# A change to a kernel

A Trainium2 kernel in Tile. Each change is traced through the code before it is run; then its result is given, and at the end why.

## The inputs

From the reference program:

~~~python
D_MODEL = 1024
BATCH = 1
SEQ = 256
DEPTH = 1
CHUNK = 64
Q_BLOCK = 128
MLA_HEADS = 8
Q_LORA = 384
KV_LORA = 256
NOPE_DIM = 64
ROPE_DIM = 32
V_DIM = 64
ROPE_THETA = 10000.0
POOL_WIDTH = 512
POOL_WINDOWS = (2, 4, 8, 16)
N_POOL_GROUPS = len(POOL_WINDOWS)
POOL_GROUP_DIM = POOL_WIDTH // N_POOL_GROUPS
MEM_LEN = 256
MEM_HEADS = 4
MEM_HEAD_DIM = D_MODEL // MEM_HEADS
N_GROUPS = 4
EXPERTS_PER_GROUP = 8
N_EXPERTS = N_GROUPS * EXPERTS_PER_GROUP
EXPERT_FF = 256
TOP_K = 2
EPS = 1e-6
IN_SPLITS = tuple(int(v) for v in np.cumsum([Q_LORA, KV_LORA, ROPE_DIM, POOL_WIDTH, D_MODEL]))
IN_COLS = Q_LORA + KV_LORA + ROPE_DIM + POOL_WIDTH + 2 * D_MODEL
DEPTH_2 = 2
GRID_W = 64
HEAD_DIM = 64
A_Q_HEADS = 8
A_KV_HEADS = 2
A_GROUP = A_Q_HEADS // A_KV_HEADS
B_HEADS = 4
B_V_DIM = 2 * HEAD_DIM
A_WIDTH = A_Q_HEADS * HEAD_DIM
B_WIDTH = B_HEADS * B_V_DIM
A_Q_COLS = A_Q_HEADS * HEAD_DIM
A_KV_COLS = A_KV_HEADS * HEAD_DIM
B_QK_COLS = 2 * B_HEADS * HEAD_DIM
N_BRANCH = 2
def setup_inputs(seed=0):
    out = dict(first_inputs(seed))
    for name, value in second_inputs(seed + 1).items():
        if name != "x":
            out[name + "_2"] = value
    return out
def setup_inputs(seed=0):
    import zlib
    import numpy as np
    out = dict(_drawn_inputs(seed))
    spreads = {}
    factors = {'mix_norm_g': 4.214,
     'q_norm_g': 8.0,
     'kv_norm_g': 7.362,
     'xattn_norm_g': 8.0,
     'mem_norm_g': 7.152,
     'b_router_group': 8.0,
     'b_router_expert': 4.045,
     'final_norm_g': 3.037,
     'ada_b_2': 4.83,
     'norm_g_2': 7.346,
     'qk_g_2': 8.0,
     'lam_p_2': 3.19,
     'subln_g_2': 38.707,
     'b_gate_2': 51.074,
     'final_g_2': 8.304}
    for name, (base, spread) in spreads.items():
        noise = np.random.default_rng([zlib.crc32(name.encode()), seed]).standard_normal(out[name].shape)
        drawn = base * np.exp(spread * noise) if base else spread * noise
        out[name] = __import__('jax').numpy.asarray(drawn.astype(out[name].dtype))
    for name, factor in factors.items():
        out[name] = (out[name] * factor).astype(out[name].dtype)
    return out
~~~

## The kernel

This version passes the check below. Parts that the changes do not touch are left out, as marked.

~~~python
import math
from contextlib import ExitStack
import numpy as np
import concourse.bass as bass
import concourse.tile as tile
from concourse import mybir
from concourse.bass import ds
F32 = mybir.dt.float32
F32R = mybir.dt.float32r
I32 = mybir.dt.int32
AF = mybir.ActivationFunctionType
ALU = mybir.AluOpType
AX = mybir.AxisListType
PSUM = bass.MemoryType.PSUM
P = 128
D = 1024
S = 256
NT = 2
KD = D // P
# ... lines 20 to 22 left out
FB = 256
NFB = FF // FB
DEPTH2 = 2
CAP = 32
MIX_S4 = 8
MIX_PT = 8
NGRP = 8
EPG = 4
OVER = 3
PIECE = 1024
N_RAW = 4
N_MORE = 11
N_HI = 8
# ... lines 36 to 40 left out
def _constants():
# ... lines 42 to 48 left out
    before = np.broadcast_to(np.tri(8, 8, -1, dtype=np.float32), (P, 8, 8))
# ... lines 50 to 62 left out
    for g, w in enumerate((2, 4, 8, 16)):
        cnt = np.minimum(t + 1, w).astype(np.float32)
        ok = (t[:, None] <= t[None, :]) & (t[:, None] > t[None, :] - w)
# ... lines 66 to 73 left out
    rows = S // 64
    row = np.repeat(np.arange(rows), 64) - rows // 2
# ... lines 76 to 100 left out
_ROWS = [
# ... lines 102 to 120 left out
ROW_OFF, NROW = _offsets([(n, w) for n, w, _ in _ROWS])
ROW_W = {n: w for n, w, _ in _ROWS}
class Piece:
    __slots__ = ("key", "kind", "n", "src", "off", "raw", "hi", "lo", "tag", "t_load", "t_hi", "place")
    def __init__(self, key, kind, n, src):
        self.key, self.kind, self.n, self.src = key, kind, n, src
        self.off = self.raw = self.hi = self.lo = self.tag = None
        self.t_load = self.t_hi = -LAG
# ... lines 129 to 131 left out
        raw = self.place[0][0] if self.tag is None else self.raw
        return raw[:, i * 512:(i + 1) * 512]
class Stream:
    def __init__(self, K, order):
        self.K = K
        self.rec = order is None
        self.order = [] if order is None else order
        self.pos = self.i_dma = self.i_hi = self.i_lo = self.clock = 0
        self.live = {"raw": 0, "hi": 0, "lo": 0, "more": 0}
        self.cap = {"raw": N_RAW, "hi": N_HI, "lo": N_HI, "more": N_MORE}
        self.more = None
        self.more_end = -1
        self.hold = self.hold_hi = math.inf
        self.extra = []
        self.deferred = []
        self.ada_done = {}
    def _load(self, p, tag):
        K = self.K
# ... lines 150 to 163 left out
    def _hi(self, p):
        K = self.K
        self.live["hi"] += 1
        p.t_hi = self.clock
        p.hi = K.wpool.tile([P, PIECE], F32R, name="whi", tag="hi", bufs=N_HI)
        for sl in self._halves(p):
            K.nc.scalar.activation(p.hi[:, sl], p.raw[:, sl], AF.Copy)
    def _lo(self, p):
        K = self.K
        self.live["lo"] += 1
        p.lo = K.wpool.tile([P, PIECE], F32R, name="wlo", tag="lo", bufs=N_HI)
        for sl in self._halves(p):
            K.nc.vector.tensor_sub(p.lo[:, sl], p.raw[:, sl], p.hi[:, sl].bitcast(F32))
        self.live[p.tag] -= 1
        p.raw = None
# ... lines 179 to 181 left out
        order, live, cap = self.order, self.live, dict(self.cap, raw=raw)
# ... lines 183 to 271 left out
    def _ada(self, p):
        _, l, m, i = p.key
        self.K.ada_piece(l, m, i, p.raw)
        self.live[p.tag] -= 1
        p.raw = None
# ... lines 277 to 294 left out
def plan(order):
# ... lines 296 to 306 left out
    at = []
# ... lines 308 to 318 left out
    for x, n in enumerate(ADA_N):
        lo, hi = first + phase.index(x) + (12 if x == 0 else 0), first + len(phase) - phase[::-1].index(x)
# ... lines 321 to 328 left out
        at[i] = (cap, at[i][1])
# ... lines 330 to 339 left out
class Kernel:
    def __init__(self, ctx, tc, aps, order):
        self.tc, self.nc, self.a = tc, tc.nc, aps
        self.ctx = ctx
        e = ctx.enter_context
        self.cpool = e(tc.tile_pool(name="cpool", bufs=1))
        self.wpool = e(tc.tile_pool(name="wpool", bufs=1))
        self.dram = e(tc.tile_pool(name="dram", bufs=1, space=bass.MemoryType.DRAM))
        self.psum = e(tc.tile_pool(name="psum", bufs=1, space=PSUM))
        self.S = Stream(self, order)
        self._filler, self._filled = [], 0
        self._later = []
# ... lines 352 to 357 left out
    def ct(self, shape, dt=F32, name="c", tag=None, bufs=1):
        return self.cpool.tile(shape, dt, name=name, tag=tag or name, bufs=bufs)
    def ps(self, tag, name="ps"):
        bufs = {"acc": 4, "mm": 2, "tr": 2}[tag]
        return self.psum.tile([P, 512], F32, name=name, tag=tag, bufs=bufs)
    def load(self, dst, src):
        self.tc.keep_in_program_order(self.nc.scalar.dma_start(dst, src))
    def row(self, dst, name, off=0, n=None, pin=True):
        n = ROW_W[name] if n is None else n
        r = self.a["rows"]
        (self.load if pin else self.nc.scalar.dma_start)(dst, bass.AP(tensor=r.tensor, offset=r.offset + ROW_OFF[name] + off,
                                              ap=[[0, P], [1, n]]))
# ... lines 370 to 377 left out
    def tr(self, out, in_):
        k = in_.shape[0]
        self.nc.tensor.transpose(out, in_, self.ident[:k, :k])
    def rsqrt(self, y, v, t, scale, n=1):
        V = self.nc.vector
# ... lines 383 to 398 left out
    def warm(self, n, after=None, tag="mm"):
# ... lines 400 to 410 left out
        return self.cpool.tile([P, 16], F32, name=name, tag="small", bufs=24)[:, :n]
    def ss(self, dst, src, scale=1.0):
# ... lines 413 to 415 left out
        return self.cpool.tile([P, 16], F32, name="stat", tag="small", bufs=24)
    def rstd(self, st, width, two=True):
        V = self.nc.vector
# ... lines 419 to 424 left out
    def split_T(self, hi, lo, src, gain=None):
        A, V = self.nc.scalar, self.nc.vector
# ... lines 427 to 432 left out
    def transpose_split(self, hi, lo, src, kts, t, k0=0):
        for b in range(0, kts, 4):
            n = min(4, kts - b)
            o = self.ps("tr")
# ... lines 437 to 456 left out
    def dense(self, name, hi, lo, kt, width, src, evac, cb=512, tag="acc", outer=None, mid=None, pre=None, post=None):
# ... lines 458 to 462 left out
        for gi, (blocks, out) in enumerate(groups):
# ... lines 464 to 471 left out
            for si, (t, (b, n, g, gn)) in enumerate(steps):
# ... lines 473 to 480 left out
                for k in range(gn):
                    sk = (slice(None), g + k, slice(t * P, (t + 1) * P))
                    self.mm3(o, hi[sk], lo[sk], p.hi[:, k * n:(k + 1) * n], p.lo[:, k * n:(k + 1) * n],
                             g + k == 0, g + k == kt - 1)
                if last and post is not None and si == len(steps) - 2:
# ... lines 486 to 492 left out
                if gi == 0 and mid is not None and t == 0 and (b, n, g, gn) == parts[-2]:
                    mid()
                self.tick()
                if si < len(steps) - 1:
                    yield False
            yield True
    def run(self, gen):
        for _ in gen:
# ... lines 501 to 512 left out
    def c_load(self, q):
        self.c_row = self.ct([P, D], name="c_row", tag="adaacc", bufs=2)
        c = self.a["c_row"]
        c = bass.AP(tensor=c.tensor, offset=c.offset, ap=[[0, P], [1, D]])
        self.tc.keep_in_program_order(q.dma_start(self.c_row, c))
    def c_silu(self):
        for sl in (slice(0, 512), slice(512, D)):
            self.nc.scalar.activation(self.c_row[:, sl], self.c_row[:, sl], AF.Silu)
    def ada_piece(self, l, m, i, raw):
        if i == 0:
            self.ada_accs[(l, m)] = self.ct([P, KD], name="acolt", tag="acol", bufs=7)
        r = self.ada_accs[(l, m)][:, i:i + 1]
        part = self.small(1, "apart")
        junk = self.ct([P, 512], mybir.dt.bfloat16, name="ajunk")
        for sl, acc, out in ((slice(0, 512), self.gcol("ada_b", (l * 9 + m) * 8 + i), part), (slice(512, D), part, r)):
            self.nc.vector.tensor_tensor_reduce(out=junk, in0=raw[:, sl], in1=self.c_row[:, sl], scale=1.0, scalar=acc,
                                                op0=ALU.mult, op1=ALU.add, accum_out=out)
    def ada_finish(self, l, m):
        nc = self.nc
        r = self.ada_accs.pop((l, m))
        if m % 3 == 1:
            g = self.gcol("norm_g", (l * 3 + m // 3) * 8, 8)
            nc.vector.scalar_tensor_tensor(r, r, 1.0, g, op0=ALU.add, op1=ALU.mult)
        elif m % 3 == 2:
            d = self.dram.tile([D], F32, name="gate", tag="gate", bufs=2)
            col, r = r, self.ct([P, D], name="growt", tag="grow", bufs=3)
            nc.gpsimd.dma_start(d.rearrange("(k p) -> p k", p=P), col)
            nc.gpsimd.dma_start(r, d.unsqueeze(0).to_broadcast([P, D]))
# ... lines 541 to 554 stand in the diff
        r = self.ct([P, D], name="growt", tag="grow", bufs=3)
        self.row(r, name, pin=pin)
        return r
    def build(self):
        nc = self.nc
        a = self.a
        A = nc.scalar
        self.h = [self.ct([P, D], name=f"h{t}") for t in range(NT)]
        self.cst = self.ct([P, 256], name="cst")
        self.ident, self.ones = self.cst[:, 0:128], self.cst[:, 128:256]
        self.cols = self.ct([P, NCOL], name="cols")
        self.xh = self.ct([P, KD, S], F32R, name="xh")
        self.xl = self.ct([P, KD, S], F32R, name="xl")
        self.ada_accs = {}
        self.zero = self.ct([P, P], mybir.dt.bfloat16, name="zero")
# ... lines 570 to 575 left out
        self.S.pump(raw=2)
        nc.sync.dma_start(self.h[1], a["x"][P:2 * P, :])
        A.dma_start(self.ones, a["ones"])
# ... lines 579 to 585 left out
    def phase(self, name):
        return self.tc.tile_pool(name=name, bufs=1, reuse_waits="tile")
    def mixer(self, nrm):
        nc, a = self.nc, self.a
        A, V, T = nc.scalar, nc.vector, nc.tensor
        nxt = None
        with self.phase("mix1") as pool:
            def s4(shape, dt=F32, name="s4"):
                return pool.tile(shape, dt, name=name, tag="s4", bufs=12)
            def pt(shape, name="pt"):
                return pool.tile(shape, F32, name=name, tag="pt", bufs=4)
            kvrow = pt([P, 256], "kvrow")
            qrow = pt([P, 384], "qrow")
            self.row(kvrow, "kv_norm_g")
            self.row(qrow, "q_norm_g")
            pos = self.ct([P, 2], I32, name="pos")
            invf = self.ct([P, 16], name="invf")
            self.load(pos, a["pos"])
            self.load(invf, a["invf"])
            cs = self.ct([P, 2, 2, 16], name="cs")
            rs = nrm.rs
            def tables():
                posf = self.small(2)
                V.tensor_copy(posf, pos)
                ang = self.ct([P, 2, 16], name="ang")
                for t in range(NT):
                    V.tensor_scalar(ang[:, t], invf, posf[:, t: t + 1], None, op0=ALU.mult)
                kk = self.ct([P, 2, 16], name="kk")
# ... lines 614 to 617 left out
                for j, quarter in ((0, 0.25), (1, 0.0)):
                    V.tensor_scalar(kk, ang, float(np.float32(0.5 / math.pi)), quarter, op0=ALU.mult, op1=ALU.add)
                    V.tensor_scalar(kk, kk, 12582912.0, None, op0=ALU.add)
                    V.tensor_scalar(kk, kk, -12582912.0, None, op0=ALU.add)
                    r = cs[:, j]
                    V.scalar_tensor_tensor(r, kk, -float(c1), ang, op0=ALU.mult, op1=ALU.add)
# ... lines 624 to 694 left out
            for gp in range(2):
                o = self.ps("acc")
                for j in range(2):
                    gi = 2 * gp + j
# ... lines 699 to 716 left out
            def pool_y():
                for gp in range(2):
                    o = self.ps("acc")
                    for j in range(2):
                        gi = 2 * gp + j
                        T.matmul(o[:, j * S:(j + 1) * S], lhsT=pw[:, gi, :], rhs=dT[:, gi, :], start=True, stop=True)
                    for j in range(2):
                        gi = 2 * gp + j
# ... lines 725 to 742 left out
                        o = self.ps("tr")
# ... lines 744 to 780 left out
                    o = self.ps("tr")
# ... lines 782 to 791 left out
                ov = self.ps("tr")
# ... lines 793 to 827 left out
    def cross(self, nrm, pool):
        nc, a = self.nc, self.a
        A, V, T = nc.scalar, nc.vector, nc.tensor
        def s8(shape, dt=F32, name="s8"):
            return pool.tile(shape, dt, name=name, tag="s8", bufs=6)
        def pt(shape, name="pt"):
            return pool.tile(shape, F32, name=name, tag="pt", bufs=5)
# ... lines 835 to 840 left out
        rs = nrm.rs
# ... lines 842 to 851 left out
            o = self.ps("tr")
# ... lines 853 to 901 left out
            o = self.ps("tr")
# ... lines 903 to 908 left out
            ov = self.ps("tr")
# ... lines 910 to 920 left out
        nxt.wr = m[:, n:n + KD * 36].rearrange("p (k n) -> p k n", k=KD)
# ... lines 922 to 933 left out
        def xo_get(q, b):
            wo[q, b] = self.S.get(("w_xo", q, b), "S", PIECE,
                                  lambda i: _kp(i["w_xo"][0][q * 256:(q + 1) * 256, b * 512:(b + 1) * 512]))
        def part(t, b, kh, o):
            for q in (2 * kh, 2 * kh + 1):
# ... lines 939 to 941 left out
                for k in range(2):
                    kt = 2 * q + k
                    sk = (slice(None), kt, slice(t * P, (t + 1) * P))
                    sl = slice(k * 512, (k + 1) * 512)
                    self.mm3(o, self.xh[sk], self.xl[sk], p.hi[:, sl], p.lo[:, sl], kt == 0, kt == KD - 1)
                if t == 1:
                    self.S.done(p)
        def oT(hp, t):
            o = self.ps("tr")
# ... lines 951 to 953 left out
            sl = (slice(None), slice(4 * hp, 4 * hp + 4), slice(t * P, (t + 1) * P))
            self.split_T(self.xh[sl], self.xl[sl], o.rearrange("p (k c) -> p k c", k=4))
        p = scores(1, 0)
        oT(0, 0)
        acc = [self.ps("acc", "xo") for _ in range(2)]
# ... lines 959 to 980 left out
    def moe(self, nrm, pool):
        nc, a, S_ = self.nc, self.a, self.S
        A, V, T = nc.scalar, nc.vector, nc.tensor
        E = 32
        def one(shape, dt=F32, name="m", bufs=1):
            return pool.tile(shape, dt, name=name, tag=name, bufs=bufs)
        def x8(shape, dt=F32, name="x8"):
            return pool.tile(shape, dt, name=name, tag="s8", bufs=6)
        def pt(shape, name):
            return pool.tile(shape, F32, name=name, tag="pt", bufs=5)
        cst, wr, br = nrm.cst, nrm.wr, nrm.br
        tri, iota = cst[:, 0:128], cst[:, 128:128 + CAP]
        down = cst[:, 128 + CAP + 256:128 + CAP + 264]
# ... lines 994 to 1013 stand in the diff
        rts = [one([P, 120], name="rt", bufs=2) for _ in range(NT)]
        def route(t):
            lgo = self.ps("mm")
            for b in range(2):
                o = self.ps("tr")
# ... lines 1019 to 1027 stand in the diff
            ex, rank = (w[:, o:o + 32].rearrange("p (g e) -> p g e", g=4) for o in (56, 80 + 8))
            lx = lg[:, 4:36].rearrange("p (g e) -> p g e", g=4)
            cmp = self.ct([P, 512], mybir.dt.bfloat16, name="ajunk")
            ge, gt = (cmp[:, o:o + 256].rearrange("p (g a b) -> p g a b", g=4, a=8) for o in (0, 256))
            V.scalar_tensor_tensor(lg, lgo[:, :36], rs[t], br, op0=ALU.mult, op1=ALU.add)
            mine, other = (lx.unsqueeze(n).to_broadcast([P, 4, 8, 8]) for n in (3, 2))
            V.tensor_tensor(ge, other, mine, op=ALU.is_ge)
            V.tensor_tensor(gt, other, mine, op=ALU.is_gt)
            V.tensor_tensor(ge, ge, before.unsqueeze(1).to_broadcast([P, 4, 8, 8]), op=ALU.mult)
# ... lines 1037 to 1047 left out
            V.tensor_reduce(gm, lx, axis=AX.X, op=ALU.max)
            V.tensor_tensor(ex, lx, gm.unsqueeze(2).to_broadcast([P, 4, 8]), op=ALU.subtract)
            A.activation(ex, ex, AF.Exp)
            V.tensor_tensor(ex, ex, m_t.bitcast(F32), op=ALU.mult)
            V.tensor_reduce(sc[:, 4:5], ex, axis=AX.XY, op=ALU.add)
            V.tensor_tensor(sc[:, 5:6], sc[:, 4:5], sc[:, 2:3], op=ALU.mult)
            V.reciprocal(sc[:, 6:7], sc[:, 5:6])
            V.tensor_scalar(cw[:, t, :E].rearrange("p (g e) -> p g e", g=4), ex, sc[:, 6:7], None, op0=ALU.mult)
            A.activation(cw[:, t, E:], rs[t], AF.Copy)
# ... lines 1057 to 1064 stand in the diff
        total = one([P, 1], name="total")
        def rank(t):
            V.tensor_scalar(off[:, t], msk[:, t].bitcast(F32), -1000.0, 1000.0, op0=ALU.mult, op1=ALU.add)
            o = rko[:, t * E:(t + 1) * E]
            if t:
# ... lines 1070 to 1108 stand in the diff
            es, gs = slice(8 * q, 8 * q + 8), slice(q * 256, (q + 1) * 256)
            def g(t):
                return V.tensor_tensor(G[:, t, es], rk[:, t, es].unsqueeze(2).to_broadcast([P, 8, CAP]),
                                       iota.unsqueeze(1).to_broadcast([P, 8, CAP]), op=ALU.is_equal)
            def mm(o, k2, t):
# ... lines 1114 to 1121 stand in the diff
                if k2 % 2:
                    V.tensor_copy(xv, ov)
                else:
                    A.activation(xv, ov, AF.Copy)
# ... lines 1126 to 1135 stand in the diff
                            ev(o[k2], k2)
                    yield
            else:
                for t in range(NT):
                    g(t)
                for k2 in range(4):
                    o = self.ps("tr")
                    for t in range(NT):
                        mm(o, k2, t)
                    ev(o, k2)
        cws, rss = one([P, NGRP], name="cws"), one([P, NGRP], name="rss")
        cwt = one([P, 2, E], name="cwt")
        def slot_weights(q):
            o = self.ps("tr")
            for j in range(2):
                for t in range(NT):
                    T.matmul(o[:, j * (E + 1):(j + 1) * (E + 1)], lhsT=Gf[:, t, (2 * q + j) * P:(2 * q + j + 1) * P],
                             rhs=cw[:, t], start=(t == 0), stop=(t == 1))
            ov = o[:, :2 * (E + 1)].rearrange("p (j e) -> p j e", j=2)
            js = slice(2 * q, 2 * q + 2)
            V.tensor_copy(rss[:, js].unsqueeze(2), ov[:, :, E:])
            V.tensor_tensor(cwt, ov[:, :, :E], blk[:, js], op=ALU.mult)
# ... lines 1158 to 1161 left out
        GT = x8([P, NGRP, S], F32R, name="GT")
        def g_T(j2):
            o = self.ps("tr")
            for j in range(2):
                for t in range(NT):
                    self.tr(o[:, (2 * j + t) * P:(2 * j + t + 1) * P], Gf[:, t, (2 * j2 + j) * P:(2 * j2 + j + 1) * P])
            A.activation(GT[:, 2 * j2:2 * j2 + 2, :], o.rearrange("p (j s) -> p j s", j=2), AF.Copy)
        acc = [[self.ps("acc", f"macc{t}{b}") for b in range(2)] for t in range(NT)]
        def combine(j, yh, yl, bs=(0, 1), last=False):
            for b in bs:
                for x in range(2 * NT):
                    t, i = (x % 2, x // 2) if last else divmod(x, 2)
                    y = (yh, yl)[i]
                    m = T.matmul(acc[t][b], lhsT=GT[:, j, t * P:(t + 1) * P], rhs=y[:, b * 512:(b + 1) * 512],
                                 start=(j == 0 and i == 0), stop=(j == NGRP - 1 and i == 1))
                    self.last_mm = m.ins
        def src(j, h, kind, k, b=0):
            def f(i):
                out = []
                for e in range(EPG * j + 2 * h, EPG * j + 2 * h + 2):
                    if kind == "gu":
                        out += [i["w_exp_gate"][0, e][k * P:(k + 1) * P], i["w_exp_up"][0, e][k * P:(k + 1) * P]]
                    else:
                        out.append(i["w_exp_down"][0, e][k * P:(k + 1) * P, b * 512:(b + 1) * 512])
                return np.concatenate(out, axis=1)
            return f
        prev = None
        for j in range(NGRP):
            gu = self.ps("mm")
            for k in range(KD):
                for h in range(2):
                    p = S_.get(("gu", j, k, h), "R", PIECE, src(j, h, "gu", k))
                    for e in (2 * h, 2 * h + 1):
                        c = (j % 2) * P + e * CAP
                        T.matmul(gu[e * CAP:(e + 1) * CAP, :], lhsT=xg[j // 2][:, k, c:c + CAP],
                                 rhs=p.half(e % 2), start=(k == 0), stop=(k == KD - 1),
                                 tile_position=(0, e * CAP))
# ... lines 1199 to 1207 stand in the diff
            hid = pt([P, FB], name="hid")
            V.scalar_tensor_tensor(hid, gu[:, FB:], cws[:, j:j + 1], si, op0=ALU.mult, op1=ALU.mult)
            if j:
                combine(j - 1, *prev)
            o = self.ps("tr")
            for k in range(2):
                self.tr(o[:, k * P:(k + 1) * P], hid[:, k * P:(k + 1) * P])
# ... lines 1215 to 1228 stand in the diff
                for k, h in ((0, 0), (0, 1), (1, 0), (1, 1)):
                    p = S_.get(("dn", j, k, b, h), "R", PIECE, src(j, h, "dn", k, b))
                    for e in (2 * h, 2 * h + 1):
                        T.matmul(ys[b][e * CAP:(e + 1) * CAP, :], lhsT=hT[:, k, e * CAP:(e + 1) * CAP],
                                 rhs=p.half(e % 2), start=(k == 0), stop=(k == 1),
                                 tile_position=(0, e * CAP))
                    S_.done(p)
                sl = slice(b * 512, (b + 1) * 512)
                with self.tc.high_priority(300 if j == NGRP - 1 else 0):
                    A.activation(yh[:, sl], ys[b], AF.Copy)
                    V.tensor_sub(yl[:, sl], ys[b], yh[:, sl].bitcast(F32))
                    if j == NGRP - 1:
                        combine(j, yh, yl, (b,), True)
                        self.res_ev(1.0)(0, b, acc[0][b])
                        fin.pre(0, b)
                        with self.tc.issue_after(fin.scaled_by_gain):
                            self.res_ev(1.0)(1, b, acc[1][b])
# ... lines 1246 to 1256 stand in the diff
        with self.tc.issue_after(fin.last[1][0]):
            self.c_silu()
# ... lines 1259 to 1275 stand in the diff
                def load(i, q):
# ... lines 1277 to 1289 stand in the diff
                V.tensor_copy(hT.rearrange("p t c -> p (t c)"), tp)
                for b in range(2):
                    for k in range(2):
                        load(k, KD + 2 * b + k)
                    for t in range(NT):
                        for k in range(2):
                            T.matmul(gu[t], lhsT=hT[:, t, k * P:(k + 1) * P], rhs=w[k], start=(k == 0), stop=(k == 1))
                        self.res_ev(1.0)(t, b, gu[t])
    def res_gate(self, t, b, o, row, f):
        V = self.nc.vector
        tmp = self.ct([P, 512], name="rg", tag="xf", bufs=2)
        sl = slice(b * 512, (b + 1) * 512)
        V.scalar_tensor_tensor(tmp, o, f, row[:, sl], op0=ALU.mult, op1=ALU.mult)
# ... lines 1303 to 1309 left out
    def ffn(self, l, w, nrm, nxt):
        nc, S_ = self.nc, self.S
        A, V, T = nc.scalar, nc.vector, nc.tensor
        with self.phase(f"ffn{l}{w}") as pool:
            i3 = 2 * w
            S_.more_places(pool, ("dn2", l, w, NFB - 1, 1))
            def gu_src(i):
                def f(inp):
                    sl = slice(i * FB, (i + 1) * FB)
# ... lines 1319 to 1322 left out
            def gu_part(o, t, q, p):
                for k in range(2):
                    kt = 2 * q + k
                    sl = (slice(None), kt, slice(t * P, (t + 1) * P))
                    self.mm3(o, self.xh[sl], self.xl[sl], p.hi[:, k * 512:(k + 1) * 512],
                             p.lo[:, k * 512:(k + 1) * 512], kt == 0, kt == KD - 1)
            def act(i, t, o):
                si = pool.tile([P, FB], F32, name="si", tag="si", bufs=2)
                A.activation(si, o[:, :FB], AF.Silu)
                pr = pool.tile([P, FB], F32, name="pr", tag="pr", bufs=4)
                V.tensor_tensor(pr, o[:, FB:], si, op=ALU.mult)
                prod[(i, t)] = pr
            hT = {}
            def tp(i, t):
                o = self.ps("tr")
# ... lines 1338 to 1340 left out
                hi = pool.tile([P, 2, P], F32R, name="hTh", tag="hTh", bufs=4)
                lo = pool.tile([P, 2, P], F32R, name="hTl", tag="hTl", bufs=4)
                self.split_T(hi, lo, o[:, :256].rearrange("p (k c) -> p k c", k=2))
                hT[(i, t)] = (hi, lo)
            def down(i, t, ps):
                hi, lo = hT.pop((i, t))
                for b in range(2):
                    for k in range(2):
                        sl = slice(b * 512, (b + 1) * 512)
                        self.mm3(acc[t][b], hi[:, k], lo[:, k], ps[k].hi[:, sl], ps[k].lo[:, sl],
                                 i == 0 and k == 0, i == NFB - 1 and k == 1)
            def dn_get(i):
                return [S_.get(("dn2", l, w, i, k), "S", PIECE,
                               lambda inp, k=k: inp["ffn_wd_2"][l, w][i * FB + k * P:i * FB + (k + 1) * P])
                        for k in range(2)]
            def gu_get(i, q):
                return S_.get(("ffn", l, w, i, q), "S", PIECE, lambda inp: _kp(gu_src(i)(inp)[q * 256:(q + 1) * 256]))
# ... lines 1358 to 1407 left out
            row = S_.ada_need(l, 3 * i3 + 2)
            def fin(t):
# ... lines 1410 to 1423 left out
    def mix2(self, l, nrm, nxt):
        nc, a, S_ = self.nc, self.a, self.S
        A, V, T = nc.scalar, nc.vector, nc.tensor
        lam_init = 0.8 - 0.6 * float(np.exp(-0.3 * l))
        with self.phase(f"mix2{l}") as pool:
            def s4(shape, dt=F32, name="s4"):
                return pool.tile(shape, dt, name=name, tag="s4", bufs=MIX_S4)
            def pt(shape, name="pt"):
                return pool.tile(shape, F32, name=name, tag="pt", bufs=MIX_PT)
# ... lines 1433 to 1474 left out
                o = self.ps("tr")
# ... lines 1476 to 1563 left out
                o = self.ps("tr")
# ... lines 1565 to 1593 left out
                ov = self.ps("tr")
# ... lines 1595 to 1609 left out
                o = self.ps("tr")
# ... lines 1611 to 1636 left out
                ov = self.ps("tr")
# ... lines 1638 to 1674 left out
            row = S_.ada_need(l, 5)
# ... lines 1676 to 1682 left out
    def g(self, *args):
        K = getattr(self, "K", self)
        with K.tc.high_priority(URGENT):
            return f(self, *args)
    return g
class NormGain:
    def __init__(self, K, name):
        self.K = K
        self.g = K.gain_row(name)
        self.xs, self.st, self.rs = [None] * NT, [None] * NT, [None] * NT
    @urgent
    def pre(self, t, b):
        K = self.K
# ... lines 1696 to 1698 left out
        sl = slice(b * 512, (b + 1) * 512)
# ... lines 1700 to 1705 left out
        K = self.K
        K.transpose_split(K.xh, K.xl, self.xs[t], KD, t)
        self.xs[t] = None
class NormFirst(NormGain):
    def __init__(self, K, name):
        self.K, self.name = K, name
        self.st, self.rs = [None] * NT, [None] * NT
    @urgent
    def pre(self, t, b):
        K = self.K
# ... lines 1716 to 1721 left out
    def post(self, t):
        K = self.K
        for b in range(2):
            o = K.ps("tr")
# ... lines 1726 to 1728 left out
            xf = K.ct([P, 4, P], name="xf", tag="xf", bufs=2)
            K.nc.vector.tensor_tensor(xf, o.rearrange("p (k c) -> p k c", k=4), K.gcol(self.name, 4 * b, 4)
                                      .unsqueeze(2).to_broadcast([P, 4, P]), op=ALU.mult)
            sl = (slice(None), slice(4 * b, 4 * b + 4), slice(t * P, (t + 1) * P))
            K.split_T(K.xh[sl], K.xl[sl], xf)
class NormOut:
    def __init__(self, K, name):
        self.K = K
        self.g = K.gain_row(name)
        self.st = [None] * NT
    @urgent
    def pre(self, t, b):
        K = self.K
# ... lines 1742 to 1744 left out
        if b == 1:
            r = K.rstd(self.st[t], D)
            for c in range(2):
                sl = slice(c * 512, (c + 1) * 512)
# ... lines 1749 to 1754 left out
class NormMod:
    def __init__(self, K, l, i):
        self.K, self.l, self.i = K, l, i
        self.xs, self.st = [None] * NT, [None] * NT
    @urgent
    def pre(self, t, b):
        K = self.K
# ... lines 1762 to 1764 left out
        if b == 1:
            self.xs[t] = K.xs_tile()
            self.scaled(t, K.h[t], K.rstd(self.st[t], D))
    def scaled(self, t, x, r):
        K = self.K
        v = K.nc.vector.tensor_scalar(self.xs[t][:, :512], x[:, :512], r, None, op0=ALU.mult)
        a = K.nc.scalar.activation(self.xs[t][:, 512:], x[:, 512:], AF.Copy, scale=r)
        return v.ins, a.ins
    @urgent
    def post(self, t):
        K = self.K
        A, V = K.nc.scalar, K.nc.vector
# ... lines 1777 to 1779 left out
        for b in range(2):
            o = K.ps("tr")
# ... lines 1782 to 1784 left out
            xf = K.ct([P, 4, P], name="xf", tag="xf", bufs=2)
            for k in range(4):
                kt = 4 * b + k
                ok = o[:, k * P:(k + 1) * P]
                if b == 0:
                    A.activation(xf[:, k], ok, AF.Identity, bias=sh[:, kt:kt + 1], scale=sc[:, kt:kt + 1])
                else:
                    V.tensor_scalar(xf[:, k], ok, sc[:, kt:kt + 1], sh[:, kt:kt + 1], op0=ALU.mult, op1=ALU.add)
            hi = K.xh[:, 4 * b:4 * b + 4, t * P:(t + 1) * P]
            lo = K.xl[:, 4 * b:4 * b + 4, t * P:(t + 1) * P]
# ... lines 1795 to 1804 stand in the diff
        V = K.nc.vector
        if b == 0:
            self.st[t] = K.stat()
            self.xs[t] = K.xs_tile()
        st = self.st[t]
        sl = slice(b * 512, (b + 1) * 512)
        xs, hs = self.xs[t][:, sl], K.h[t][:, sl]
        self.scaled_by_gain = V.tensor_tensor(xs, hs, self.g[:, sl], op=ALU.mult).ins
        if b == 0:
            junk = K.ct([P, 512], mybir.dt.bfloat16, name="ajunk")
            V.tensor_tensor_reduce(out=junk, in0=hs, in1=hs, scale=1.0, scalar=0.0, op0=ALU.mult, op1=ALU.add,
                                   accum_out=st[:, 0:1])
            K.ss(st[:, 5:6], xs)
        else:
            K.ss(st[:, 1:2], hs)
            V.scalar_tensor_tensor(st[:, 7:8], st[:, 0:1], EPS, st[:, 5:6], op0=ALU.mult, op1=ALU.add)
            V.tensor_scalar(st[:, 7:8], st[:, 7:8], EPS * EPS * D, None, op0=ALU.add)
            K.ss(st[:, 6:7], xs)
            V.scalar_tensor_tensor(st[:, 8:9], st[:, 1:2], EPS, st[:, 7:8], op0=ALU.mult, op1=ALU.add)
            V.tensor_scalar(st[:, 8:9], st[:, 8:9], st[:, 6:7], None, op0=ALU.add)
            K.rsqrt(st[:, 10:11], st[:, 8:9], st[:, 9:10], math.sqrt(D))
            self.last[t] = self.scaled(t, self.xs[t], st[:, 10:11])
    def rest(self, t):
        h = self.K.h[t]
        self.K.nc.vector.scalar_tensor_tensor(h, h, self.K.rstd(self.st[t], D), self.g, op0=ALU.mult, op1=ALU.mult)
_FIXED = [
    ("x", (S, D)), ("c_row", (D,)), ("mem", (S, D)), ("cols", (P, NCOL)), ("rows", (NROW,)),
    ("pool_w", (4, P, P)), ("w_router", (D, 36)),
]
def _build(order):
# ... lines 1835 to 1838 left out
    for name, shape in _FIXED + [(k, v.shape) for k, v in consts.items()]:
        aps[name] = nc.dram_tensor(f"in_{name}_dram", shape, F32, kind="ExternalInput").ap()
    aps["pos"] = nc.dram_tensor("in_pos_dram", (P, 2), I32, kind="ExternalInput").ap()
    n = P * PIECE
# ... lines 1843 to 1851 left out
    aps["w"] = nc.dram_tensor("in_w_dram", (n,), F32, kind="ExternalInput").ap()
    aps["wm"] = nc.dram_tensor("in_wm_dram", (192, P, PIECE), F32, kind="ExternalInput").ap()
    aps["out"] = nc.dram_tensor("out_0_dram", (S, D), F32, kind="ExternalOutput").ap()
# ... lines 1855 to 1858 left out
def _arrays(inputs, order, consts):
# ... lines 1860 to 1864 left out
    arr["in_cols_dram"] = np.ascontiguousarray(np.concatenate([f(i) for _, f in _COLS], axis=1))
    arr["in_rows_dram"] = np.ascontiguousarray(np.concatenate([np.asarray(f(i)).reshape(-1) for _, _, f in _ROWS]))
    arr["in_pool_w_dram"] = np.ascontiguousarray(i["pool_w"][0])
    arr["in_w_router_dram"] = np.ascontiguousarray(np.concatenate([i["w_router_group"][0], i["w_router_expert"][0]], axis=1))
    arr["in_pos_dram"] = np.ascontiguousarray(i["positions"].reshape(NT, P).T)
    w, wm = [], []
    for p in order:
        v = p.src(i)
        (wm if p.kind == "R" else w).append(np.ascontiguousarray(v).reshape(-1))
# ... lines 1874 to 1876 left out
def kernel(**inputs):
    from concourse.bass_utils import run_bass_kernel_spmd
    _, order, _ = _build(None)
# ... lines 1880 to 1882 left out
~~~

## The check

Each version is built for the chip and then run in the instruction-level simulator with its race detector on. The run must end, and the outputs must be finite and agree with the reference within bounds. A version can fail by a data race, a semaphore race, a deadlock, NaN or inf, wrong values, a read of memory that it has not written, or a refusal by the build. The simulator fills memory that was never written with NaN and refuses most reads of bytes that still belong to an earlier tile. Tile gives a tile its slot at its first write; tiles of one tag take their slots in the order in which the code first writes them, while other ready work may be reordered; a deadlock over slots is found when the kernel is built.

## Change 1, to the kernel above

~~~diff
--- before.py
+++ after.py
@@ -541,14 +541,17 @@
         self.S.ada_done[(l, m)] = r
     def xs_tile(self, dt=F32, name="xs"):
         return self.cpool.tile([P, D], dt, name=name, tag="xs", bufs=2)
-    def gain_row_pe(self, name, tile):
+    def gain_rows(self, name, tile):
+        rows = self.a["rows"]
+        r = [tile()[0:1] for _ in range(2)]
+        for b in range(2):
+            self.load(r[b], bass.AP(tensor=rows.tensor, offset=rows.offset + ROW_OFF[name] + b * 512, ap=[[0, 1], [1, 512]]))
+        return r
+    def gain_row_pe(self, rows):
         r = self.ct([P, D], name="growt", tag="grow", bufs=3)
-        rows = self.a["rows"]
         for b in range(2):
-            row = tile()[0:1]
-            self.load(row, bass.AP(tensor=rows.tensor, offset=rows.offset + ROW_OFF[name] + b * 512, ap=[[0, 1], [1, 512]]))
             o = self.ps("tr")
-            self.nc.tensor.matmul(o, lhsT=self.ones[0:1], rhs=row, start=True, stop=True)
+            self.nc.tensor.matmul(o, lhsT=self.ones[0:1], rhs=rows[b], start=True, stop=True)
             self.nc.scalar.activation(r[:, b * 512:(b + 1) * 512], o, AF.Copy)
         return r
     def gain_row(self, name, pin=True):
@@ -994,20 +997,20 @@
         before = cst[:, 128 + CAP + 264:].rearrange("p (a b) -> p a b", a=8)
         blk = cst[:, 128 + CAP:128 + CAP + 256].rearrange("p (j e) -> p j e", j=NGRP)
         xf = [self.ct([P, 4, P], name="xf", bufs=2) for _ in range(2)]
-        ws = [x8([P, 2, PIECE], name="w") for _ in range(3)]
-        xnT = x8([P, KD, S], name="xnT")
+        ws = [x8([P, 2, PIECE], name="w") for _ in range(4)]
         ex = [([self.ct([P, D], name="adaacc", bufs=2)], True) for _ in range(2)]
         ex.append(([x.rearrange("p k c -> p (k c)") for x in xf], True))
-        ex += [([self.ct([P, D], name="wgrow", tag="grow", bufs=3)], False) for _ in range(2)]
-        ex += [([w[:, i]], n == 0) for n, w in enumerate(ws) for i in range(2)]
-        ex += [([pt([P, 512], "wpt") for _ in range(2)], False) for _ in range(2)]
+        ex += [([self.ct([P, D], name="wgrow", tag="grow", bufs=3)], n == 1) for n in range(2)]
+        ex += [([w[:, i]], n < 2) for n, w in enumerate(ws) for i in range(2)]
+        ex[-4:-4] = [([pt([P, 512], "wpt") for _ in range(2)], False) for _ in range(2)]
         S_.extra += ex
         S_.pump()
         trr, onr = one([P, P], F32R, name="trr"), one([P, P], F32R, name="onr")
         A.activation(trr, tri, AF.Copy)
         A.activation(onr, self.ones, AF.Copy)
         xn, rs = nrm.xs, nrm.rs
-        G = x8([P, 2, E, CAP], F32R, name="G")
+        G = x8([P, 2, E, CAP], name="G")
+        xnT = G[:, 1].rearrange("p e s -> p (e s)").rearrange("p (b c) -> p b c", b=2)
         cw = one([P, 2, E + 1], name="cw")
         cwo = one([P, 2, E], name="cwo")
         msk = one([P, 2, E], F32R, name="msk")
@@ -1019,9 +1022,9 @@
                 for k in range(4):
                     kt = 4 * b + k
                     self.tr(o[:, k * P:(k + 1) * P], xn[t][:, kt * P:(kt + 1) * P])
-                A.activation(xnT[:, 4 * b:4 * b + 4, t * P:(t + 1) * P], o.rearrange("p (k c) -> p k c", k=4), AF.Copy)
+                A.activation(xnT[:, b], o, AF.Copy)
             for k in range(KD):
-                m = T.matmul(lgo[:, :36], lhsT=xnT[:, k, t * P:(t + 1) * P], rhs=wr[:, k], start=(k == 0),
+                m = T.matmul(lgo[:, :36], lhsT=xnT[:, k // 4, (k % 4) * P:(k % 4 + 1) * P], rhs=wr[:, k], start=(k == 0),
                              stop=(k == KD - 1))
             w = rts[t]
             lg, ohg, key, gm, sc = w[:, 0:36], w[:, 36:40], w[:, 40:44], w[:, 44:48], w[:, 48:56]
@@ -1057,8 +1060,6 @@
             if t == 1:
                 self.warm(WARM[2], m.ins, "tr")
             return chosen.ins
-        hi = [self.xh.rearrange("p k s -> p (k s)")[:, t * D:(t + 1) * D] for t in range(NT)]
-        lo = [self.xl.rearrange("p k s -> p (k s)")[:, t * D:(t + 1) * D] for t in range(NT)]
         off = one([P, 2, E], name="off")
         rk = one([P, 2, E], name="rk2")
         rko = self.ps("mm", "rk")
@@ -1070,39 +1071,33 @@
                 T.matmul(o, lhsT=onr, rhs=msk[:, 0], start=True, stop=False)
             T.matmul(o, lhsT=trr, rhs=msk[:, t], start=t == 0, stop=True)
             V.tensor_tensor(rk[:, t], o, off[:, t], op=ALU.add)
-        def split(t, b):
-            sl = slice(b * 512, (b + 1) * 512)
-            A.activation(hi[t][:, sl], xn[t][:, sl], AF.Copy)
-            V.tensor_sub(lo[t][:, sl], xn[t][:, sl], hi[t][:, sl].bitcast(F32))
         for _ in range(2):
             next(nrm.tail)
         with self.tc.high_priority(100):
             route(0)
             rank(0)
         self.run(nrm.tail)
-        S_.extra.append(([self.ct([P, D], name="wgrow", tag="grow", bufs=3)], False))
+        S_.extra += [([self.ct([P, KD, S], name="w" + x, tag=x).rearrange("p k s -> p (k s)")[:, i * D:(i + 1) * D]], x == "xh")
+                     for x in ("xh", "xl") for i in range(2)]
+        S_.extra.append(([self.ct([P, D], name="wgrow", tag="grow", bufs=3)], True))
         S_.pump()
-        split(0, 0)
-        split(0, 1)
         with self.tc.high_priority(100):
             chosen = route(1)
             with self.tc.issue_after(chosen):
                 rank(1)
-                split(1, 0)
         def count():
             o = self.ps("tr")
             for t in range(NT):
                 T.matmul(o[:, :E], lhsT=onr, rhs=msk[:, t], start=t == 0, stop=t == 1)
             V.tensor_reduce(total, o[:, :E], axis=AX.X, op=ALU.max)
-        Gr = G.rearrange("p t e s -> p t (e s)")
-        Gf = G.bitcast(F32).rearrange("p t e s -> p t (e s)")
+        Gf = G.rearrange("p t e s -> p t (e s)")
         xg = []
         def overflow():
             cnti = one([P, 1], I32, name="cnti")
             V.tensor_copy(cnti, total)
             V.tensor_scalar(cwo, rk, float(CAP) - 0.5, None, op0=ALU.is_ge)
             V.tensor_tensor(cwo, cwo, cw[:, :, :E], op=ALU.mult)
-            self.overflow(xnT, cwo, rs, cnti, pool)
+            self.overflow(xn, cwo, rs, cnti, pool)
         def gather(q):
             x = x8([P, KD, 2 * P], name="xg")
             xg.append(x)
@@ -1114,8 +1109,8 @@
                 for kk in range(2):
                     c = (2 * k2 + kk) * P
                     ok = o[:, kk * 256:(kk + 1) * 256]
-                    T.matmul(ok, lhsT=hi[t][:, c:c + P], rhs=Gr[:, t, gs], start=(t == 0 and kk == 0), stop=False)
-                    T.matmul(ok, lhsT=lo[t][:, c:c + P], rhs=Gr[:, t, gs], start=False, stop=(t == 1 and kk == 1))
+                    T.matmul(ok, lhsT=xn[t][:, c:c + P], rhs=Gf[:, t, gs], start=(t == 0 and kk == 0),
+                             stop=(t == 1 and kk == 1))
             def ev(o, k2):
                 xv = x[:, 2 * k2:2 * k2 + 2, :]
                 ov = o.rearrange("p (k c) -> p k c", k=2)
@@ -1126,10 +1121,7 @@
             if q == 0:
                 o = [self.ps("acc", "xg") for _ in range(4)]
                 for t in range(NT):
-                    gi = g(t)
-                    if t == 1:
-                        with self.tc.issue_after(gi.ins):
-                            split(1, 1)
+                    g(t)
                     for k2 in range(4):
                         mm(o[k2], k2, t)
                         if t == 1:
@@ -1199,9 +1191,9 @@
                     S_.done(p)
                 if k == 1 and j % 2 == 0:
                     slot_weights(j // 2)
-                if k == 2 and j % 2 == 0:
+                if k == 2 and j % 2 == 1:
                     g_T(j // 2)
-                if k == 3 and j % 2 == 0 and j < NGRP - 2:
+                if k == 3 and j % 2 == 1 and j < NGRP - 2:
                     self.run(gather(j // 2 + 1))
             si = pt([P, FB], name="si")
             A.activation(si, gu[:, :FB], AF.Silu, scale=rss[:, j:j + 1])
@@ -1215,14 +1207,10 @@
             hT = pt([P, 2, P], name="hT")
             V.tensor_copy(hT, o[:, :256].rearrange("p (k c) -> p k c", k=2))
             ys = [self.ps("tr", "y"), self.ps("mm", "y")]
-            if j < NGRP - 1:
-                yh, yl = self.xs_tile(F32R, "yh"), self.xs_tile(F32R, "yl")
-            else:
-                y = x8([P, 2, D], F32R, name="y")
-                yh, yl = y[:, 0], y[:, 1]
-            prev = (yh, yl)
+            y = self.ct([P, 2, D], F32R, name="y", tag="xl")
+            prev = yh, yl = y[:, 0], y[:, 1]
             if j == 2:
-                fin = NormFinal(self, "final_norm_g", 0, 0, lambda: pt([P, 512], "grow1"))
+                fin = NormFinal(self, 0, 0, rows)
             if j == NGRP - 1:
                 S_.hold_after(0, 1)
             for b in range(2):
@@ -1246,11 +1234,14 @@
                         fin.pre(1, b)
                         if b == 1:
                             self.warm(WARM[3], self.last_mm)
+            if j == 1:
+                rows = self.gain_rows("final_norm_g", lambda: pt([P, 512], "grow1"))
             if j == OVER:
                 overflow()
         S_.hold = S_.hold_hi = math.inf
         with self.tc.issue_after(fin.last[0][0]), self.tc.issue_after(fin.last[0][1]):
             S_.pump()
+        self.xh, self.xl = (self.ct([P, KD, S], F32R, name=x) for x in ("xh", "xl"))
         with self.tc.high_priority(300):
             fin.post(0)
         self.c_load(nc.sync)
@@ -1259,17 +1250,25 @@
             for t in range(NT):
                 fin.rest(t)
         return fin
-    def overflow(self, xnT, cwo, rs, cnti, pool):
+    def overflow(self, xn, cwo, rs, cnti, pool):
         nc, a = self.nc, self.a
         A, V, T = nc.scalar, nc.vector, nc.tensor
         wm = a["wm"]
         E = mybir.EngineType
         n = nc.values_load(cnti[0:1, 0:1], engines=[E.PE, E.Activation, E.DVE, E.Pool], min_val=0, max_val=S)
         w = [pool.tile([P, 512], F32, name="wo", tag="pt", bufs=5) for _ in range(2)]
-        si, hid, hT = (pool.tile([P, NT, FB], F32, name=x, tag="pt", bufs=5) for x in ("si", "hid", "hT"))
+        hid, hT, xT = (pool.tile([P, NT, FB], F32, name=x, tag="pt", bufs=5) for x in ("hid", "hT", "xT"))
+        xd = self.dram.tile([KD, P, S], F32, name="xT", tag="xT", bufs=1)
         wc = pool.tile([P, NT], F32, name="wc")
         gu, tp = [self.ps("mm") for _ in range(NT)], self.ps("tr")
         with self.tc.If(n > CAP):
+            for t in range(NT):
+                for b in range(2):
+                    for k in range(4):
+                        self.tr(tp[:, k * P:(k + 1) * P], xn[t][:, b * 512 + k * P:b * 512 + (k + 1) * P])
+                    V.tensor_copy(w[1], tp)
+                    nc.gpsimd.dma_start(xd[4 * b:4 * b + 4, :, t * P:(t + 1) * P].rearrange("k p c -> p k c"),
+                                        w[1].rearrange("p (k c) -> p k c", k=4))
             for e in range(NGRP * EPG):
                 j, h = divmod(e, EPG)
                 sl = slice((h % 2) * 512, (h % 2 + 1) * 512)
@@ -1277,13 +1276,14 @@
                     nc.gpsimd.dma_start(w[i], wm[j * 24 + 2 * q + h // 2][:, sl])
                 for k in range(KD):
                     load(k % 2, k)
+                    nc.gpsimd.dma_start(xT[:, k % 2], xd[k])
                     for t in range(NT):
-                        T.matmul(gu[t], lhsT=xnT[:, k, t * P:(t + 1) * P], rhs=w[k % 2], start=(k == 0),
+                        T.matmul(gu[t], lhsT=xT[:, k % 2, t * P:(t + 1) * P], rhs=w[k % 2], start=(k == 0),
                                  stop=(k == KD - 1))
                 for t in range(NT):
-                    A.activation(si[:, t], gu[t][:, :FB], AF.Silu, scale=rs[t])
+                    A.activation(hid[:, t], gu[t][:, :FB], AF.Silu, scale=rs[t])
                     V.tensor_tensor(wc[:, t:t + 1], cwo[:, t, e:e + 1], rs[t], op=ALU.mult)
-                    V.scalar_tensor_tensor(hid[:, t], gu[t][:, FB:], wc[:, t:t + 1], si[:, t], op0=ALU.mult,
+                    V.scalar_tensor_tensor(hid[:, t], gu[t][:, FB:], wc[:, t:t + 1], hid[:, t], op0=ALU.mult,
                                            op1=ALU.mult)
                     for k in range(2):
                         self.tr(tp[:, (2 * t + k) * P:(2 * t + k + 1) * P], hid[:, t, k * P:(k + 1) * P])
@@ -1795,10 +1795,10 @@
             A.activation(hi, xf, AF.Copy)
             V.tensor_sub(lo, xf, hi.bitcast(F32))
 class NormFinal(NormMod):
-    def __init__(self, K, name, l, i, tile):
+    def __init__(self, K, l, i, rows):
         super().__init__(K, l, i)
         self.last = [None] * NT
-        self.g = K.gain_row_pe(name, tile)
+        self.g = K.gain_row_pe(rows)
     @urgent
     def pre(self, t, b):
         K = self.K
~~~

### Trace

1. The diff, in its order.
 - `gain_row_pe` splits in two: `gain_rows` loads two [1,512] rows into `pt` tiles, and `gain_row_pe(rows)` does the matmuls and the ACT copy.
 - `moe` head: `ws` goes from 3 to 4 tiles in tag `s8` (bufs 6). The `xnT` tile is dropped, and `xnT` becomes a view of `G[:, 1]`. `G` goes from F32R to F32. The `ex` order and flags change.
 - `route`: new indices into `xnT`.
 - `hi`, `lo` and `split` go. `xh`/`xl` tags give four weight places.
 - `gather` multiplies `xn` by `Gf` in fp32.
 - `g_T` and later gathers move to odd `j`.
 - `y` lives in tag `xl`. `rows` is loaded at the end of `j == 1`.
 - `self.xh, self.xl` are recreated after the loop.
 - `overflow` rebuilds the transpose through DRAM tile `xd`. `si` merges into `hid`, and `xT` is new in `pt`.
 - `NormFinal` takes `rows`.

2. Does the view have the right shape? `G` is [128,2,32,32]. `G[:, 1]` is 32*32 = 1024 floats, which become [128,2,512]. `A.activation(xnT[:, b], o, AF.Copy)` writes 512 columns. Block kt=4b+k sits at columns k*128 of half b. The read for k=0 takes half 0, columns 0:128; k=5 takes half 1, 128:256; k=7 takes half 1, 384:512. All agree with the transposes.

3. Can route(1) or the gather destroy bytes still needed? Route(0) writes and reads all 1024 floats, then route(1) overwrites them. The only later user was `overflow(xnT, ...)`, now given `xn`. `g(1)` writes `G[:, 1, es]` after route(1) in program order. View and `G` are one tile, so the accesses overlap in its history and are ordered. `g(0)` touches only `G[:, 0]`. Later gathers write slices 8q:8q+8, all of which are written before any read. After gather(q), `Gf` columns for q are read only by `slot_weights(q)` and `g_T(q)`. Closed.

4. PSUM groups in `gather`: for q=0, t=0, the matmul at kk=0 has start=True and clears the bank's bits. The kk=1 matmul has start=False and finds clear bits on its 256 columns, so it overwrites. At t=1 both add, and the last stops. This is the legal one-clear idiom of the Trainium skill's PSUM page. Each output is 256 columns, two per 2 KiB bank. For q>0, `o` is per k2 and t runs 0,1 inside it, with the same result. Operands `xn[t]` and `Gf` are both F32; selecting by one-hot in fp32 loses nothing against the hi/lo pair.

5. Loop placement. NGRP is 8, so j runs 0..7.
 - `k == 3 and j % 2 == 1 and j < 6` gives gather(1), gather(2), gather(3) at j=1,3,5. `xg[j//2]` is first needed at j=2,4,6.
 - `g_T(j//2)` runs at j=1,3,5,7 with k=2. Its columns of `GT` are first used by `combine(j - 1)`, after the k loop of the same j: j=1 reads GT[:,0]; j=7 reads GT[:,6].
 - `combine(1)` runs at j=2, after g_T(0).
 - `slot_weights(q)` at j=2q, k=1 follows gather(q).
 Every index exists before its read.

6. Slots of `s8`: ws0..ws3, G and xg0 fill six. Earlier it was three ws, xnT, G and xg0, also six, with `xnT` kept to the overflow. The seventh, GT, is first written at j=1, k=2, and the eighth, xg1, at j=1, k=3. Does either wait on something later than itself? By then 16 `gu` and 8 `dn` pieces of j=0 and six or eight of j=1 have been used. The ws0 and ws1 places are entries 5..8 of `ex`; the slice insertion puts the `wpt` entries at 9,10 and ws2, ws3 at 11..14. Early places carry early pieces if taken in list order. The old code asked for GT at j=0, k=2, much sooner. xg2 at j=3 can take xg0's slot. No cycle is visible; the placement policy of `_load` is left out.

7. `pt` has 5 slots. `gain_rows` takes two at the end of j=1, and j=2 adds si, hid, hT: exactly 5. `NormFinal(self, 0, 0, rows)` comes after hT(2) and reads both rows, releasing them before si(3). In `overflow`: two `w`, hid, hT, xT is 5 again, each [128,512] floats or equal size. `wpt` pieces are places 9,10, earlier than before. `rows` is bound at j=1 and used at j=2. The matmul reads `rows[b]` [1,512] with `ones[0:1]`: contraction 1, output one bank. Closed.

8. `xh`/`xl` as places. The comprehension makes a separate tile for each i, so wxh0 and wxh1 share the one slot of tag `xh`. The second load waits for the first piece's matmuls, giving serial use. Are the pieces consumed in order? The first piece precedes the second in the stream, so its matmuls need nothing from the later load. The old xh/xl tiles' last readers are in `nrm.tail`, run before this point; `split` is gone.

9. `y` in tag `xl`, one slot: y(0) waits for wxl1's piece. If that piece belongs to gu of j=1, PE reaches it before `combine(0)`. Meanwhile ys(0) holds one `tr` and one `mm` slot, gu(1) has the other `mm`, and g_T and gather cycle the other `tr`. Their ACT evacuations are ready work and can be scheduled ahead of y(0). If the piece were `dn` of j=1, `combine(0)` would wait on y(0), and y(0) on that piece. The added places are numbers 15..18 of the list. With four raws that is around piece 22, and even sixteen more places keep it within gu of j=1 (24..39). The exact policy is in lines left out. For later j, y(j) waits on `combine(j - 1)`, issued earlier in iteration j. Closed as far as printed.

10. `xn` lifetime: tag `xs` has two slots and xn holds both until `overflow` at j=3. The former users yh, yl moved to `xl`. The next `xs` tile is `fin.pre(0, 0)` at j=7. No wait on a later release. `nrm.xs` was read after the tail by `split` before, so its entries are still tiles.

11. `overflow` body. Four transposes fill `tp`, a VectorE copy fills `w[1]`, then a DMA goes to xd[4b:4b+4, :, t*128..]: 4x128x128 on both sides, with partition in dim 0 on the SBUF side. All 8 blocks and 256 columns are written before `xd[k]` is read. `xT[:, k % 2]` is [128,256] and S=FB=256. The reads are ordered after the writes by the DRAM tile's dependencies, as the Trainium skill's DMA page requires a completion wait and not queue order. `hid` is read and written at the same elements, on one stream. No GpSimd instruction touches PSUM.

12. The tail: `self.xh, self.xl` are new F32R tiles, written by `fin.post` before ffn reads them through `self`. `xl` waits for `combine(7)`, earlier in the code. `xl` is 8192 bytes for y and for [8,256], so no tag grows.

13. Weighing: no certain fault was found. The riskiest new access is the write of y(0) into tag `xl` behind the weight piece; it is closed by `combine(j - 1, *prev)` standing after the gu loop, provided the place holds a piece no later than gu of j=1. The remaining risk is a slot deadlock through unseen stream code. The forecast is a pass.

Verdict before the run: it passes the check (chance of passing: 77 in 100).

### Result

The version deadlocked.

~~~text
DeadlockException: Deadlock detected!
Tile wxh_2922 (needed by I-2927, InstDMACopy from kernel.py::155) is waiting for a slot of tag 'xh' of pool 'cpool' (bufs=1); all of that tag's slots are held by wxh_2921.
Tile w_3245 (needed by I-3246, InstDMACopy from kernel.py::160) is waiting for a slot of tag 'raw' of pool 'wpool' (bufs=4); all of that tag's slots are held by w_3034, w_3038, w_3042, w_3046.
Tile w_3304 (needed by I-3305, InstDMACopy from kernel.py::160) is waiting for a slot of tag 'hi' of pool 'wpool' (bufs=8); all of that tag's slots are held by w_3110, w_3120, w_3128, w_3139, w_3147, w_3155, w_3169, w_3204.
Tile w_3308 (needed by I-3309, InstDMACopy from kernel.py::160) is waiting for a slot of tag 'lo' of pool 'wpool' (bufs=8); all of that tag's slots are held by w_3116, w_3124, w_3135, w_3143, w_3151, w_3165, w_3200, w_3208.
If the tiles on a line above must be live at the same time, raise bufs= for their tag or give some of them another tag.
  line 1880, in kernel: nc, order, consts = _build(plan(order))
  line 1855, in _build: with tile.TileContext(nc) as tc, ExitStack() as ctx:
~~~

## Trying a fix

The first line is the root: `wxh_2922`, wanted by the load I-2927, waits for tag `xh`, whose one slot `wxh_2921` holds. The new comprehension calls `self.ct` once per `i`, so both halves of `xh` become whole tiles. Step 8 took that for harmless serial use. Both loads are traced ahead of `route(1)` and `gather`. `wxh_2921` is freed only after the matmuls of all the pieces that the stream loads into it, which need that later work. I-2927 likely stands in a queue that this work also needs, which closes a cycle. The `raw`, `hi` and `lo` lines name later weight tiles, likely stalled behind it. Tag `xl` has the same slip. One tile per tag must supply both places as views, as each `ws` tile does; raising `bufs` would add space instead of sharing.

~~~diff
--- before.py
+++ after.py
@@ -1078,6 +1078,6 @@
             rank(0)
         self.run(nrm.tail)
-        S_.extra += [([self.ct([P, KD, S], name="w" + x, tag=x).rearrange("p k s -> p (k s)")[:, i * D:(i + 1) * D]], x == "xh")
-                     for x in ("xh", "xl") for i in range(2)]
+        wx = [(x, self.ct([P, KD, S], name="w" + x, tag=x).rearrange("p k s -> p (k s)")) for x in ("xh", "xl")]
+        S_.extra += [([w[:, i * D:(i + 1) * D]], x == "xh") for x, w in wx for i in range(2)]
         S_.extra.append(([self.ct([P, D], name="wgrow", tag="grow", bufs=3)], True))
         S_.pump()
~~~

Each tag now has one 2048-column tile carrying two disjoint 1024-column places, so the second load no longer waits for the first piece's matmuls. No space is added. The tile is now freed only after both pieces: `y` of j = 0 in tag `xl` therefore still waits until both `xl` pieces have been used, which is safe if they are used no later than the `gu` loop of j = 1. That rests on stream lines left out, and a later slot cycle or another fault could have been hidden. A pass is more likely than not. Chance of passing: 77 in 100.

The patched version passed the check.

The run confirms that sharing one tile per tag cures the fault, and that the other waits needed no change of their own. It does not show the rest of the cycle, in particular which queue I-2927 held up and which pieces sat in `wxh_2921`; there the try guessed at left-out lines. The `xl` half was not tested alone, and the patched version was not run on a chip. Nothing of the change is given up, and both places of a tag can be loaded together.

## Why change 1 failed

The rule comes from the code: `ct` defaults to `bufs=1`, so a tag used through it without `bufs=` has one slot, and two tiles of that tag cannot be live together. A list of places promises the stream that each entry can be filled on its own, and this list promised more than the slots could give.

Before the change no place of the stream lay in these tags: `xh` and `xl` held one tile each, sliced by `t` for `hi` and `lo`.

On a chip. The build stops while the instructions are being ordered, so no program exists and nothing reaches a chip.

The trace in hindsight. Step 8 went wrong. It saw that "wxh0 and wxh1 share the one slot of tag `xh`", then closed on "The first piece precedes the second in the stream, so its matmuls need nothing from the later load". That checks only the order of the pieces. It assumed that the waiting load holds up nothing else, although `load` shows that this kernel pins the order of some of its DMAs with `keep_in_program_order`. Whether the stream's own loads are pinned stands in lines left out.

The printed `ex` list gave the contrast: `adaacc` lends two tiles with `bufs=2`, `grow` is declared with `bufs=3`, and each `ws` tile lends two slices of itself. The new `xh` and `xl` entries offer two tiles on one slot.

Step 9 inherited the error: it counted places 15 to 18 without asking whether both places of a tag could be filled at once. Step 13 named the write of y(0) into `xl` as the riskiest access, but the fault lay in `xh`, and the patched version keeps that write.

Step 10 has a false release point that did not decide the result. `mm` now reads `xn[t]`, so `xn` is held until gather(3) at j=5, not until `overflow` at j=3. The next `xs` tile comes at j=7, so the step's conclusion stands.

To carry over. When retired buffers are lent to a prefetch stream as extra places, count the `tile()` calls per tag against `bufs`. Two places that the stream may fill at the same time should be two slices of one tile or have two slots, and consumers running in order do not by themselves show that a waiting load is harmless.
